# A change to a kernel

A Trainium2 kernel in raw Bass for eight cores. Each change is traced through the code before it is run; then its result is given, and at the end why.

## The inputs

From the reference program:

~~~python
D_MODEL = 1024
BATCH = 4
SEQ = 4096
DEPTH = 1
DEC_BATCH = 16
DEC_SEQ = 16
PAST_LEN = 4096
CHUNK = 64
D_MIX = D_MODEL
D_POOL = D_MIX // 2
D_CONV = D_MIX - D_POOL
POOL_WINDOWS = (2, 4, 8, 16)
N_POOL_GROUPS = len(POOL_WINDOWS)
POOL_GROUP = D_POOL // N_POOL_GROUPS
POOL_HIST = max(POOL_WINDOWS) - 1
CONV_WIDTH = 31
CONV_HIST = CONV_WIDTH - 1
D_IN = 2 * D_POOL + 3 * D_CONV
RMS_EPS = 1e-6
LN_EPS = 1e-5
kernel_name = "hymba_pool_conformer_stream"
def setup_inputs(seed: int = 0) -> dict:
    key = jax.random.key(seed)
    ks = jax.random.split(key, 16)
    f32 = jnp.float32
    nrm = lambda k, s: jax.random.normal(k, s, f32)
    return {
        'x_prompt': nrm(ks[0], (BATCH, SEQ, D_MODEL)),
        'x_sample': nrm(ks[1], (DEC_BATCH, DEC_SEQ, D_MODEL)),
        'cache_pool': nrm(ks[2], (DEPTH, DEC_BATCH, POOL_HIST, D_POOL)),
        'cache_conv': 0.5 * nrm(ks[3], (DEPTH, DEC_BATCH, CONV_HIST, D_CONV)),
        'norm_g': 1.0 + 0.05 * nrm(ks[4], (DEPTH, D_MODEL)),
        'w_in': nrm(ks[5], (DEPTH, D_MODEL, D_IN)) * D_MODEL ** -0.5,
        'pool_mix': nrm(ks[6], (DEPTH, N_POOL_GROUPS, POOL_GROUP, POOL_GROUP)) * POOL_GROUP ** -0.5,
        'pool_scale': 1.0 + 0.1 * nrm(ks[7], (DEPTH, D_POOL)),
        'dw_w': nrm(ks[8], (DEPTH, CONV_WIDTH, D_CONV)) * CONV_WIDTH ** -0.5,
        'dw_b': 0.02 * nrm(ks[9], (DEPTH, D_CONV)),
        'ln_g': 1.0 + 0.05 * nrm(ks[10], (DEPTH, D_CONV)),
        'ln_b': 0.02 * nrm(ks[11], (DEPTH, D_CONV)),
        'pw_w': nrm(ks[12], (DEPTH, D_CONV, D_CONV)) * D_CONV ** -0.5,
        'pw_b': 0.02 * nrm(ks[13], (DEPTH, D_CONV)),
        'w_out': nrm(ks[14], (DEPTH, D_MIX, D_MODEL)) * D_MIX ** -0.5,
        'final_g': 1.0 + 0.05 * nrm(ks[15], (D_MODEL,)),
    }
~~~

## The kernel

This version passes the check below. Parts that the changes do not touch are left out, as marked.

~~~python
import functools
from contextlib import ExitStack
import numpy as np
import concourse.bass as bass
import concourse.mybir as mybir
from concourse.bass_utils import run_bass_kernel_spmd
F32 = mybir.dt.float32
BF16 = mybir.dt.bfloat16
ALU = mybir.AluOpType
AF = mybir.ActivationFunctionType
class Sched:
    def __init__(self, nc):
        self.nc = nc
        self.ops = []
        self.last_w = {}
        self.readers = {}
        self.last_dma = {}
        self.cur_batch = {}
        self.batch_last = {}
        self.over = []
    def op(self, eng, fn, reads=(), writes=(), dma=None, batch=None):
        idx = len(self.ops)
        deps = set()
        for k in reads:
            if k in self.last_w:
                deps.add(self.last_w[k])
        for k in writes:
            if k in self.last_w:
                deps.add(self.last_w[k])
            deps.update(self.readers.get(k, ()))
            if k not in self.last_w:
                for new, olds in self.over:
                    if k.startswith(new):
                        for old in olds:
                            if old in self.last_w:
                                deps.add(self.last_w[old])
                            deps.update(self.readers.get(old, ()))
        same_batch = (batch is not None and self.cur_batch.get(dma) == batch)
        if dma is not None and dma in self.last_dma and not same_batch:
            deps.add(self.last_dma[dma])
        deps.discard(idx)
        self.ops.append(dict(eng=eng, fn=fn, deps=deps, dma=dma, batch=batch))
        if batch is not None:
            self.cur_batch[dma] = batch
            self.batch_last[(dma, batch)] = idx
        if dma is not None:
            self.last_dma[dma] = idx
        for k in writes:
            self.last_w[k] = idx
            self.readers[k] = set()
        for k in reads:
            self.readers.setdefault(k, set()).add(idx)
        return idx
    def emit(self, stack):
# ... lines 55 to 67 left out
        for i, o in enumerate(ops):
            need = {}
            for d in o['deps']:
                if ops[d]['batch'] is not None:
                    if o['batch'] == ops[d]['batch'] and o['dma'] == ops[d]['dma']:
                        continue
                    d = self.batch_last[(ops[d]['dma'], ops[d]['batch'])]
                sd = ops[d]['stream']
                if sd == 'pe' and o['eng'] == 'pe' and o['dma'] is None:
                    continue
                if sd not in need or pos[d] > pos[need[sd]]:
# ... lines 79 to 98 left out
        for st in cnt:
            nm = ('d_' + st[1]) if isinstance(st, tuple) else ('e_' + st)
            sems[st] = stack.enter_context(nc.semaphore(nm))
        nwait = 0
        for i, o in enumerate(ops):
            e = engs[o['eng']]
            ws = list(o['waits'])
            attach = ws.pop() if (ws and o['fn'] is not None) else None
            for d in ws:
                e.wait_ge(sems[ops[d]['stream']], val[d])
# ... lines 109 to 120 left out
NPH = 16
NQ = 4
TAU = 128
VT = 130
UT = 129
WINS = (2, 4, 8, 16)
NTAP = 31
NG = 64
GCH = 8
NCHUNK = 8
EPS_RMS = 1e-6
EPS_LN = 1e-5
NPP = 153
NHG = 4
NXA = 8
def build_program():
    nc = bass.Bass("TRN2", target_bir_lowering=False)
    def din(name, shape):
        return nc.dram_tensor(name, list(shape), F32, kind="ExternalInput").ap()
    def dout(name, shape):
        return nc.dram_tensor(name, list(shape), F32, kind="ExternalOutput").ap()
# ... lines 142 to 151 left out
    rows_d = din("rows", (1, 512))
    wt_d = din("wtab", (128, NCHUNK, 384))
    pp_d = din("pp", (128, NPP))
    id_d = din("ident", (128, 128))
# ... lines 156 to 158 left out
    vd_d = nc.dram_tensor("vdram", [NQ, 512, 4 * VT], BF16, kind="Internal").ap()
    base = (nc.sbuf_base + 63) // 64 * 64
    top = nc.sbuf_usable_end
    with ExitStack() as st:
        def at(off, name, shape, dt):
            n = 1
            for s_ in shape[1:]:
                n *= s_
            n *= 2 if dt == BF16 else 4
            off = (off + 31) // 32 * 32
            assert base + off + n <= top, (name, base + off + n, top)
            return nc.alloc_sbuf_tensor_at(name, list(shape), dt, offset=base + off), off + n
# ... lines 171 to 178 left out
        z_vs = o
        VS, o = at(o, "VS", (128, NG, VT), BF16)
        STG = {}
        for i, m in enumerate((8, 9, 10, 11)):
            STG[m], z = at(16384 + 4096 * i, "STG%d" % m, (128, 1024), F32)
        for i, m in enumerate((0, 4, 1, 5)):
            STG[m], z = at(z_win + 24576 + 4096 * i, "STG%d" % m, (128, 1024), F32)
        for i, m in enumerate((2, 6, 3, 7)):
            STG[m], z = at(z_vs + 4096 * i, "STG%d" % m, (128, 1024), F32)
        MIXC = [None, None]
        MIXC[0], z = at(z_vs, "MIXC0", (128, 4, 512), BF16)
        MIXC[1], z = at(z, "MIXC1", (128, 4, 512), BF16)
        assert z <= o
        z_u = o
        U, o = at(o, "U", (128, 4, NPH, UT), F32)
        CO, z = at(z_u, "CO", (128, NPH, 512), F32)
        assert z <= o
        z_a = o
        XA = []
        for k in range(4):
            t, o = at(o, "XA%d" % k, (128, 1024), F32)
            XA.append(t)
        HG = []
        for k in range(NHG):
            t, o = at(o, "HG%d" % k, (128, 1024), BF16)
            HG.append(t)
        THH, o = at(o, "THH", (128, 4, 64), F32)
        SGPH, o = at(o, "SGPH", (128, 4, 32), F32)
        PRODS, o = at(o, "PRODS", (128, 2, 16, NTAP), F32)
        PSA, o = at(o, "PSA", (128, 2, 32), F32)
        ONE, o = at(o, "ONE", (1, 128), F32)
        PSB, o = at(o, "PSB", (128, 2, 32), F32)
        PL, z = at(z_a, "PL", (128, 4, NPH, TAU), BF16)
        z_p = z
        PA, z = at(z, "PA", (128, NPH, UT), F32)
        PB, z = at(z, "PB", (128, NPH, UT), F32)
        o = max(o, z)
        SGC = [None, None]
        SGC[0], z = at(z_p, "SGC0", (128, 4, 512), F32)
        SGC[1], z = at(z, "SGC1", (128, 4, 512), F32)
        assert z <= o
        z_v = o
        VST = [None, None]
        VST[0], o = at(o, "VST0", (128, 4, 4, VT), BF16)
        VST[1], o = at(o, "VST1", (128, 4, 4, VT), BF16)
        TH = [None, None]
        TH[0], o = at(o, "TH0", (128, 512), F32)
        TH[1], o = at(o, "TH1", (128, 512), F32)
        SGP = [None] * 4
        SGP[2], z = at(z_v, "SGP2", (128, 512), F32)
        SGP[3], z = at(z, "SGP3", (128, 512), F32)
        SGP[0], z = at(o - 4096, "SGP0", (128, 512), F32)
        SGP[1], z = at(z, "SGP1", (128, 512), F32)
        assert z <= o
        LNOT, z = at(z_v, "LNOT", (128, 4, 512), BF16)
        LNZH, z = at(z, "LNZH", (32, 512), F32)
        ST, z = at(z, "ST", (128, 540), F32)
        assert z <= o - 4096
        assert z <= o
        z_w = o
        WT = [None] * 4
        for k in range(3):
            WT[k], o = at(o, "WT%d" % k, (128, 24, 128), BF16)
        z = z_w
        for k in range(4, NXA):
            t, z = at(z, "XA%d" % k, (128, 1024), F32)
            XA.append(t)
        XR = [None] * 4
        z = z_w
        for k in range(4):
            XR[k], z = at(z, "XR%d" % k, (128, 1024), F32)
        assert z <= o
        GB, z = at(o, "GB", (128, 1024), F32)
        WT[3], o = at(o, "WT3", (128, 24, 128), BF16)
        WTAB = [None, None]
        WTAB[0], o = at(o, "WTAB0", (128, 24, 16), F32)
        WTAB[1], o = at(o, "WTAB1", (128, 24, 16), F32)
        FGB, z = at(z_win + 24576, "FGB", (128, 1024), F32)
        ID32, o = at(o, "ID32", (128, 128), F32)
        IDB, o = at(o, "IDB", (128, 128), BF16)
        PP, o = at(o, "PP", (128, NPP), F32)
        o = (o + 31) // 32 * 32
        NEGH, o = at(o, "NEGH", (128, 4), F32)
        STAT, o = at(o, "STAT", (128, 72), F32)
        BNS, o = at(o, "BNS", (128, 17, 6), F32)
        MV, o = at(o, "MV", (128, 17, 2), F32)
        RLN, o = at(o, "RLN", (128, 17), F32)
        NMR, o = at(o, "NMR", (128, 17), F32)
        o = (o + 31) // 32 * 32
        IOT, o = at(o, "IOT", (128, 16), F32)
        CNT, o = at(o, "CNT", (128, 16), F32)
        INV, o = at(o, "INV", (128, 4, 16), F32)
        T16, o = at(o, "T16", (128, 16), F32)
        V32T, o = at(o, "V32T", (128, 4, 32), F32)
        VH, o = at(o, "VH", (128, 4, 16, 2), BF16)
        XH, o = at(o, "XH", (64, 1024), F32)
        HTH, o = at(o, "HTH", (128, 8, 64), BF16)
        US, o = at(o, "US", (128, 4, 2, 32), F32)
        VS32, o = at(o, "VS32", (128, 4, 2, 48), F32)
        PLS, o = at(o, "PLS", (128, 4, 32), BF16)
        PMW, o = at(o, "PMW", (128, 4, 128), BF16)
        z = 2048
        SGCH, o = at(o, "SGCH", (128, 4, 32), F32)
        COS, o = at(o, "COS", (128, 4, 32), F32)
        MIXPH, o = at(o, "MIXPH", (128, 4, 32), BF16)
        MIXCH, z = at(z, "MIXCH", (128, 4, 32), BF16)
        LNOTH, z = at(z, "LNOTH", (128, 4, 32), BF16)
        o_end = o
        PSB_ = [st.enter_context(nc.psum_tensor("PS%d" % s, [128, 512], F32)) for s in range(8)]
        PSH = [p.bitcast(BF16)[:] for p in PSB_]
        S = Sched(nc)
        k_win = ['WIN%d' % m for m in range(12)]
        k_u = ['U%dq%d' % (c, q) for c in range(4) for q in range(4)] + ['U%dh' % c for c in range(4)]
        k_a = ['XA%d' % k for k in range(NXA)] + ['HG%d' % k for k in range(NHG)] + ['PSA', 'PSB', 'PRS', 'ONE'] + \
            ['THH%d' % c for c in range(4)] + ['SGPH%d' % c for c in range(4)]
        k_v = ['VST%dc%d' % (s, c) for s in range(2) for c in range(4)] + ['VST0h', 'VST1h', 'TH0', 'TH1']
        k_w = ['WT%d_%d' % (s, j) for s in range(4) for j in range(8)]
        k_v0 = ['VST0c%d' % c for c in range(4)] + ['VST0h']
        k_v1 = ['VST1c%d' % c for c in range(4)] + ['VST1h']
        k_h0 = ['HT%d' % p for p in range(4)]
        for p in range(8, 16):
            S.over.append(('HT%d' % p, ['STG%d' % m for m in (8, 9, 10, 11)]))
        for m in (12, 16):
            S.over.append(('WIN%d' % m, ['STG%d' % i for i in (0, 4, 1, 5)]))
        for q in range(4):
            S.over.append(('VS%d' % q, ['STG%d' % i for i in (2, 6, 3, 7)]))
        for new, olds in (
                ('WOUT', k_win), ('PWW', k_win), ('DWB', k_win),
                ('MIXC', ['VS%d' % q for q in range(4)]), ('CO', k_u),
                ('PL', k_a), ('PA', k_a), ('PB', k_a), ('SGC', ['PA', 'PB']),
                ('SGP0', ['TH0']), ('SGP1', ['TH1']), ('SGP2', k_v0), ('SGP3', k_v0),
                ('LNOT', k_v0 + ['SGP2', 'SGP3']), ('LNZH', k_v0 + k_v1), ('XR', k_w),
                ('WT0_', ['XA%d' % k for k in range(4, NXA)]), ('WT1_', ['XA%d' % k for k in range(4, NXA)]),
                ('WT2_', ['XA%d' % k for k in range(4, NXA)]), ('WT3_', ['GB']), ('STO', k_v1),
                ('FGB', ['WIN12']),
                ('JUNKB', k_h0),
                ('MIXCH', k_h0), ('THLNO', k_h0), ('T16', [])):
            S.over.append((new, olds))
        held = set()
        cnt = dict(ps=0, hg=0, th=0, sgp=0, lt=0)
        def psum():
            while cnt['ps'] % 8 in held:
                cnt['ps'] += 1
            i = cnt['ps'] % 8
            cnt['ps'] += 1
            return i, 'PS%d' % i
        def r3(ap, a):
            return ap.rearrange("p (a b) -> p a b", a=a)
        def load(dst, src, key, chan, eng='sp', extra=()):
            S.op(eng, lambda e: e.dma_start(out=dst, in_=src), writes=[key] + list(extra), dma=chan)
        def act(out, in_, func, reads, writes, **kw):
            S.op('act', lambda e: e.activation(out=out, in_=in_, func=func, **kw), reads=reads, writes=writes)
        def tt(out, a, b, op, reads, writes, eng='dve'):
            S.op(eng, lambda e: e.tensor_tensor(out=out, in0=a, in1=b, op=op), reads=reads, writes=writes)
        def ts(out, a, s1, op0, reads, writes, s2=None, op1=None, eng='dve'):
            if op1 is None:
                S.op(eng, lambda e: e.tensor_scalar(out=out, in0=a, scalar1=s1, scalar2=None, op0=op0),
                     reads=reads, writes=writes)
            else:
                S.op(eng, lambda e: e.tensor_scalar(out=out, in0=a, scalar1=s1, scalar2=s2, op0=op0, op1=op1),
                     reads=reads, writes=writes)
        def stt(out, a, s, b, op0, op1, reads, writes):
            S.op('dve', lambda e: e.scalar_tensor_tensor(out=out, in0=a, scalar=s, in1=b, op0=op0, op1=op1),
                 reads=reads, writes=writes)
        def mm(out, lhsT, rhs, start, stop, reads, writes):
            S.op('pe', lambda e: e.matmul(out, lhsT=lhsT, rhs=rhs, start=start, stop=stop),
                 reads=reads, writes=writes)
        def tr(out, in_, ident, reads, writes):
            S.op('pe', lambda e: e.transpose(out=out, in_=in_, identity=ident), reads=reads, writes=writes)
        MU, MVB, MVA, MGP, MGC = 8, 0, 4, 12, 16
        wkey = {}
        def load_win(lo, hi, chan):
            for m in range(lo, hi):
                wkey[m] = 'WIN%d' % lo
            S.op('pool', lambda e: e.dma_start(out=WIN[:, lo:hi, :],
                                               in_=win_d[:, lo:hi].rearrange("p m k c -> p m (k c)")),
                 writes=['WIN%d' % lo], dma=chan)
        def stage_win(m, eng):
            load(STG[m][:], win_d[:, m].rearrange("p k c -> p (k c)"), 'STG%d' % m, 'w%d' % m, eng)
        def cast_win(m, eng):
            wkey[m] = 'WIN%d' % m
            S.op(eng, lambda e: e.tensor_copy(out=WIN[:, m, :], in_=STG[m][:]), reads=['STG%d' % m],
                 writes=['WIN%d' % m])
        def wk(m, k):
            return WIN[:, m, k * 128:(k + 1) * 128]
        xt_d = xp_d.rearrange("(t p) d -> p t d", p=NPH)
        def load_x(p, eng='sp'):
            s = p % NXA
            load(XA[s][:], xt_d[p], 'XA%d' % s, 'xa%d' % s, eng)
        def gain():
            S.op('dve', lambda e: e.memset(ONE[:], 1.0), writes=['ONE'])
            for hf in range(2):
                b, bk = psum()
                mm(PSB_[b][:], ONE[:], XH[0:1, hf * 512:(hf + 1) * 512], True, True, ['ONE', 'GROW'], [bk])
                S.op('dve', lambda e, b=b, hf=hf: e.tensor_copy(out=GB[:, hf * 512:(hf + 1) * 512], in_=PSB_[b][:]),
                     reads=[bk], writes=['GB'])
        hg_of = {}
        def stat(i, kind):
            c = i * 4 + kind
            return STAT[:, c:c + 1], 'ST%d' % c
        def rms(i, xt, xk, a, npart, junk, junkk):
            ss, ssk = stat(i, a)
            rs, rsk = stat(i, a + 1)
            S.op('act', lambda e: e.activation(out=junk, in_=xt, func=AF.Square, scale=1.0 / 32.0,
                                               accum_out=ss[0:npart, :]),
                 reads=[xk, 'STAT'], writes=[ssk, junkk])
            ts(ss[0:npart, :], ss[0:npart, :], EPS_RMS, ALU.add, [ssk], [ssk])
            tt(rs[0:npart, :], ss[0:npart, :], NEGH[0:npart, 0:1], ALU.pow, [ssk, 'NEGH', 'STAT'], [rsk], eng='pool')
            return rs, rsk
        def pre(p):
            n = 64 if p == 'h' else 128
            i = 16 if p == 'h' else p
            xt = XH[0:64, :] if p == 'h' else XA[p % NXA][:]
            xk = 'XH' if p == 'h' else 'XA%d' % (p % NXA)
            h = cnt['hg'] % NHG
            cnt['hg'] += 1
            rs, rsk = rms(i, xt, xk, 0, n, HG[h][0:n, :], 'HG%d' % h)
            hg_of[p] = h
            stt(HG[h][0:n, :], xt, rs[0:n, :], GB[0:n, :], ALU.mult, ALU.mult, [xk, rsk, 'GB'], ['HG%d' % h])
        def trans(p):
            n = 64 if p == 'h' else 128
            h = hg_of[p]
            b, bk = psum()
            for k in range(8):
                tr(PSH[b][:, k * n:(k + 1) * n], HG[h][0:n, k * 128:(k + 1) * 128], IDB[0:n, 0:n],
                   ['HG%d' % h, 'IDB'], [bk])
            if p == 'h':
                act(HTH[:], r3(PSH[b][:, 0:512], 8), AF.Copy, [bk], ['HTH'])
            else:
                q, pq = p // 4, p % 4
                act(HT[:, q, :, pq * 128:(pq + 1) * 128], r3(PSH[b], 8), AF.Copy, [bk], ['HT%d' % p])
        def proj(q, m):
            b, bk = psum()
            if q == 'h':
                n = 64 if m < 12 else 32
                for k in range(8):
                    mm(PSB_[b][:, 0:n], wk(m, k), HTH[:, k, 0:n], k == 0, k == 7, [wkey[m], 'HTH'], [bk])
            else:
                hk = ['HT%d' % (4 * q + j) for j in range(4)]
                for k in range(8):
                    mm(PSB_[b][:], wk(m, k), HT[:, q, k, :], k == 0, k == 7, [wkey[m]] + hk, [bk])
            return PSB_[b], bk
        def u_unit(q, c):
            acc, bk = proj(q, MU + c)
            if q == 'h':
                act(US[:, c, :, 16:32], r3(acc[:, 0:32], 2), AF.Copy, [bk], ['USn%d' % c])
                act(U[:, c, :, 0:1], acc[:, 32:64].rearrange("p (a b) -> p a b", b=2)[:, :, 1:2], AF.Copy,
                    [bk], ['U%dh' % c])
            else:
                act(U[:, c, 4 * q:4 * q + 4, 1:UT], r3(acc[:], 4), AF.Copy, [bk], ['U%dq%d' % (c, q)])
        def u_tiles(q):
            bs = [psum() for _ in range(4)]
            held.update(b for b, _ in bs)
            def tile(j, cs=(0, 1, 2, 3)):
                for c in cs:
                    for k in range(8):
                        mm(PSB_[bs[c][0]][:, j * 128:(j + 1) * 128], wk(MU + c, k),
                           HT[:, q, k, j * 128:(j + 1) * 128], k == 0, k == 7, [wkey[MU + c], 'HT%d' % (4 * q + j)],
                           [bs[c][1]])
            def out():
                for c in range(4):
                    act(U[:, c, 4 * q:4 * q + 4, 1:UT], r3(PSB_[bs[c][0]][:], 4), AF.Copy, [bs[c][1]],
                        ['U%dq%d' % (c, q)])
                    held.discard(bs[c][0])
            return tile, out
        def v_unit(q, c):
            acc, bk = proj(q, MVB + c)
            if q == 'h':
                act(THH[:, c, :], acc[:, 0:64], AF.Tanh, [bk], ['THH%d' % c], scale=0.5)
                acc2, bk2 = proj(q, MVA + c)
                stt(VS32[:, c, :, 32:48], r3(THH[:, c, 0:32], 2), 1.0, r3(acc2[:, 0:32], 2), ALU.add, ALU.mult,
                    [bk2, 'THH%d' % c], ['VSn%d' % c])
                stt(VH[:, c, :, :], THH[:, c, 32:64].rearrange("p (a b) -> p a b", b=2), 1.0,
                    acc2[:, 32:64].rearrange("p (a b) -> p a b", b=2), ALU.add, ALU.mult,
                    [bk2, 'THH%d' % c], ['VH%d' % c])
                return
            t = cnt['th'] % 2
            cnt['th'] += 1
            act(TH[t][:], acc[:], AF.Tanh, [bk], ['TH%d' % t], scale=0.5)
            acc2, bk2 = proj(q, MVA + c)
            s = q % 2
            th3, ac3 = r3(TH[t][:], 4), r3(acc2[:], 4)
            stt(VST[s][:, c, :, 2:VT], th3, 1.0, ac3, ALU.add, ALU.mult, [bk2, 'TH%d' % t], ['VST%dc%d' % (s, c)])
            v32 = V32T[:, c, :].rearrange("p (t a) -> p a t", t=2)[:, 4 * q:4 * q + 4, :]
            stt(v32, th3[:, :, 126:128], 1.0, ac3[:, :, 126:128], ALU.add, ALU.mult,
                [bk2, 'TH%d' % t], ['V32T%d_%d' % (q, c)])
        def v_halo(q):
            s = q % 2
            S.op('pool', lambda e: e.tensor_copy(out=VST[s][:, :, :, 0:2], in_=VH[:, :, 4 * q:4 * q + 4, :]),
                 reads=['VH%d' % c for c in range(4)], writes=['VST%dh' % s])
        def v_shuffle(q):
            s = q % 2
            S.op('sp', lambda e: e.dma_start(
                out=vd_d[q].rearrange("(c p) x -> p c x", p=128), in_=VST[s][:].rearrange("p c a x -> p c (a x)")),
                reads=['VST%dc%d' % (s, c) for c in range(4)] + ['VST%dh' % s], writes=['VD%d' % q], dma='vw%d' % s)
            S.op('sp', lambda e: e.dma_start(
                out=VS[32 * q:32 * q + 32, :, :],
                in_=vd_d[q].rearrange("(g j) (a x) -> (j a) g x", j=8, a=4)),
                reads=['VD%d' % q], writes=['VS%d' % q], dma='vr%d' % s)
        def add(out, a, b, rd, wr):
            tt(out, a, b, ALU.add, rd, wr)
        def pool_init():
            for t, k in ((PA, 'PA'), (PB, 'PB')):
                S.op('dve', lambda e, t=t: e.memset(t[:, :, 0:1], 0.0), writes=[k])
        def pool_group(c):
            uk = ['U%dq%d' % (c, q) for q in range(4)] + ['U%dh' % c]
            u3 = U[:, c]
            bufs = [(PA[:], 'PA'), (PB[:], 'PB')]
            items = []
            src, sk = u3, uk
            k = 1
            def level(dst, dk, src, sk, k):
                add(dst[:, k:16, :], src[:, k:16, :], src[:, 0:16 - k, :], sk, [dk])
                add(dst[:, 0:k, 1:UT], src[:, 0:k, 1:UT], src[:, 16 - k:16, 0:TAU], sk, [dk])
            def last(src, sk):
                stt(PL[:, c, :, :], src[:, :, 1:UT], 1.0 / WINS[c], u3[:, :, 1:UT], ALU.mult, ALU.subtract,
                    sk + uk, ['PL%d' % c])
                tt(T16[:], src[:, :, 1:2].rearrange("p a b -> p (a b)"), INV[:, c, :], ALU.mult,
                   sk + ['INV%d' % c], ['T16'])
                tt(PL[:, c, :, 0:1].rearrange("p a b -> p (a b)"), T16[:],
                   u3[:, :, 1:2].rearrange("p a b -> p (a b)"), ALU.subtract, ['T16'] + uk, ['PL%d' % c])
            n = 0
            while k < WINS[c]:
                dst, dk = bufs[n % 2]
                n += 1
                items.append(functools.partial(level, dst, dk, src, sk, k))
                src, sk = dst, [dk]
                k *= 2
            items.append(functools.partial(last, src, sk))
            return items
        def pool_sample():
            for m, w in enumerate(WINS):
                uk = ['USn%d' % m, 'USh%d' % m]
                us = US[:, m]
                src, sk = us, uk
                bufs = [(PSA, 'PSA'), (PSB, 'PSB')]
                k = 1
                n = 0
                lo = 16 - (w - 1)
                while k < w:
                    dst, dk = bufs[n % 2]
                    n += 1
                    lo += k
                    add(dst[:, :, lo:32], src[:, :, lo:32], src[:, :, lo - k:32 - k], sk, [dk])
                    src, sk = dst, [dk]
                    k *= 2
                assert lo == 16
                stt(r3(PLS[:, m, :], 2), src[:, :, 16:32], 1.0 / w, us[:, :, 16:32], ALU.mult, ALU.subtract,
                    sk + uk, ['PLS%d' % m])
        def gp_unit(q, c):
            acc, bk = proj(q, MGP + c)
            b, pk = psum()
            if q == 'h':
                act(SGPH[:, c, :], acc[:, 0:32], AF.Silu, [bk], ['SGPH%d' % c])
                mm(PSB_[b][:, 0:32], PMW[:, c, :], PLS[:, c, :], True, True, ['PMW', 'PLS%d' % c], [pk])
                stt(MIXPH[:, c, :], PSB_[b][:, 0:32], PP[:, c:c + 1], SGPH[:, c, :], ALU.mult, ALU.mult,
                    [pk, 'PP', 'SGPH%d' % c], ['MIXPH%d' % c])
                return
            s = cnt['sgp'] % 4
            cnt['sgp'] += 1
            act(SGP[s][:], acc[:], AF.Silu, [bk], ['SGP%d' % s])
            plq = PL[:, c, 4 * q:4 * q + 4, :].rearrange("p a b -> p (a b)")
            mm(PSB_[b][:], PMW[:, c, :], plq, True, True, ['PMW', 'PL%d' % c], [pk])
            stt(plq, PSB_[b][:], PP[:, c:c + 1], SGP[s][:], ALU.mult, ALU.mult,
                [pk, 'PP', 'SGP%d' % s], ['MIXP%d_%d' % (q, c)])
        def load_wt(ch):
            load(WTAB[ch % 2][:].rearrange("p a b -> p (a b)"), wt_d[:, ch, :], 'WTAB%d' % (ch % 2),
                 'wtab%d' % (ch % 2))
        def build_wt(ch, js=range(8)):
            s = ch % 4
            for j in js:
                act(WT[s][:, :, j * 16:(j + 1) * 16], WTAB[ch % 2][:], AF.Copy, ['PP', 'WTAB%d' % (ch % 2)],
                    ['WT%d_%d' % (s, j)], scale=PP[:, 13 + j:14 + j])
            if 7 in js and ch + 2 < NCHUNK:
                load_wt(ch + 2)
        vsk = ['VS%d' % q for q in range(4)]
        def conv_chunk(ch):
            s = ch % 4
            for hf in range(2):
                b, bk = psum()
                for gl in range(4):
                    g = ch * 8 + hf * 4 + gl
                    for bb in range(3):
                        mm(PSB_[b][:, gl * 128:(gl + 1) * 128], VS[:, g, 2 - bb:2 - bb + 128],
                           WT[s][:, (hf * 4 + gl) * 3 + bb, :], bb == 0, bb == 2,
                           vsk + ['WT%d_%d' % (s, j) for j in range(8)], [bk])
                c0 = (ch * 8 + hf * 4) * 8
                tt(CO[:, :, c0:c0 + 32], PSB_[b][:].rearrange("p (c t) -> p t c", t=16),
                   DWB[:, c0:c0 + 32].unsqueeze(1).to_broadcast([128, 16, 32]),
                   ALU.add, [bk, 'DWB'], ['CO%d_%d' % (ch, hf)])
        cok = ['CO%d_%d' % (ch, hf) for ch in range(8) for hf in range(2)]
        def conv_sample(cs):
            for c in cs:
                dw = PP[:, 21 + 31 * c:21 + 31 * c + 31]
                for s in range(2):
                    row = VS32[:, c, s, 2:33]
                    win = bass.AP(row.tensor, row.offset, [list(row.ap[0]), [1, 16], [1, NTAP]])
                    tt(PRODS[:, s], win, dw.unsqueeze(1).to_broadcast([128, 16, NTAP]), ALU.mult,
                       ['VSn%d' % c, 'VSh%d' % c, 'PP'], ['PRS'])
                S.op('dve', lambda e, c=c: e.tensor_reduce(
                    out=COS[:, c, :], in_=PRODS[:].rearrange("p s t k -> p (s t) k"),
                    axis=mybir.AxisListType.X, op=ALU.add),
                    reads=['PRS'], writes=['CS%d' % c])
                ts(COS[:, c, :], COS[:, c, :], 0.5, ALU.mult, ['CS%d' % c, 'PP'], ['CS%d' % c],
                   s2=PP[:, 4 + c:5 + c], op1=ALU.add)
        def ln_stats(q):
            for p in range(4 * q, 4 * q + 4):
                S.op('dve', lambda e, p=p: e.bn_stats(out=BNS[:, p, :], in_=CO[:, p, :]),
                     reads=cok, writes=['BNS%d' % p])
            for p in range(4 * q, 4 * q + 4):
                S.op('dve', lambda e, p=p: e.bn_aggr(out=MV[:, p, :], in_=BNS[:, p, :]),
                     reads=['BNS%d' % p], writes=['MV%d' % q])
            ln_rs(4 * q, 4, 128, 'MV%d' % q, 'RLN%d' % q, 'NMR%d' % q)
        def ln_rs(i, w, n, mk, rk, nk):
            rs, nm = RLN[0:n, i:i + w], NMR[0:n, i:i + w]
            ts(rs, MV[0:n, i:i + w, 1:2].rearrange("p a b -> p (a b)"), EPS_LN, ALU.add, [mk], [rk])
            tt(rs, rs, NEGH[0:n, 0:w], ALU.pow, [rk, 'NEGH'], [rk], eng='pool')
            stt(nm, MV[0:n, i:i + w, 0:1].rearrange("p a b -> p (a b)"), -1.0, rs, ALU.mult, ALU.mult, [mk, rk], [nk])
        def ln_apply_p(q, pq):
            p = 4 * q + pq
            act(CO[:, p, :], CO[:, p, :], AF.Identity, cok + ['RLN%d' % q, 'NMR%d' % q], ['CZ%d' % p],
                scale=RLN[:, p:p + 1], bias=NMR[:, p:p + 1])
        def ln_apply(q):
            for pq in range(4):
                ln_apply_p(q, pq)
        def lno_trans(q):
            for c in range(4):
                b, bk = psum()
                for pq in range(4):
                    tr(PSB_[b][:, pq * 128:(pq + 1) * 128], CO[:, 4 * q + pq, c * 128:(c + 1) * 128], ID32[:],
                       ['CZ%d' % (4 * q + pq), 'ID32'], [bk])
                act(LNOT[:, c, :], PSB_[b][:], AF.Silu, [bk, 'PP'], ['LNOT%d' % c],
                    scale=PP[:, 145 + c:146 + c], bias=PP[:, 149 + c:150 + c])
        def ln_h():
            b, bk = psum()
            for c in range(4):
                tr(PSB_[b][0:32, c * 128:(c + 1) * 128], COS[:, c, :], ID32[:], ['CS%d' % c, 'ID32'], [bk])
            S.op('dve', lambda e: e.bn_stats(out=BNS[0:32, 16, :], in_=PSB_[b][0:32, :]), reads=[bk], writes=['BNS16'])
            S.op('dve', lambda e: e.bn_aggr(out=MV[0:32, 16, :], in_=BNS[0:32, 16, :]), reads=['BNS16'],
                 writes=['MVh'])
            ln_rs(16, 1, 32, 'MVh', 'RLNh', 'NMRh')
            act(LNZH[:], PSB_[b][0:32, :], AF.Identity, [bk, 'RLNh', 'NMRh'], ['LNZH'],
                scale=RLN[0:32, 16:17], bias=NMR[0:32, 16:17])
        def lno_trans_h():
            b, bk = psum()
            for c in range(4):
                tr(PSB_[b][:, c * 32:(c + 1) * 32], LNZH[:, c * 128:(c + 1) * 128], ID32[0:32, 0:32],
                   ['LNZH', 'ID32'], [bk])
            for c in range(4):
                act(LNOTH[:, c, :], PSB_[b][:, c * 32:(c + 1) * 32], AF.Silu, [bk, 'PP'], ['THLNO'],
                    scale=PP[:, 145 + c:146 + c], bias=PP[:, 149 + c:150 + c])
        def pw(q):
            s = q if q == 'h' else q % 2
            n = 32 if q == 'h' else 512
            src = LNOTH if q == 'h' else LNOT
            for m in range(4):
                b, bk = psum()
                for c in range(4):
                    mm(PSB_[b][:, 0:n], PWW[:, c, m * 128:(m + 1) * 128], src[:, c, 0:n], c == 0, c == 3,
                       ['PWW', 'THLNO' if q == 'h' else 'LNOT%d' % c], [bk])
                dst = MIXCH[:, m, :] if q == 'h' else MIXC[s][:, m, :]
                sg = SGCH[:, m, :] if q == 'h' else SGC[s][:, m, :]
                stt(dst, PSB_[b][:, 0:n], PP[:, 8 + m:9 + m], sg, ALU.add, ALU.mult,
                    [bk, 'PP', ('SGCH_%d' % m if q == 'h' else 'SGC%s_%d' % (s, m))], [('MIXCH_%d' % m if q == 'h' else 'MIXC%s_%d' % (s, m))] )
        def gc_unit(q, m):
            acc, bk = proj(q, MGC + m)
            if q == 'h':
                act(SGCH[:, m, :], acc[:, 0:32], AF.Silu, [bk], ['SGCH_%d' % m])
            else:
                act(SGC[q % 2][:, m, :], acc[:], AF.Silu, [bk], ['SGC%d_%d' % (q % 2, m)])
        def load_xr(p):
            s = p % 4
            load(XR[s][:], xt_d[p], 'XR%d' % s, 'xr%d' % s, 'sp')
        def out_mm(p, nh):
            b, bk = psum()
            n = 32 if p == 'h' else 128
            for e_ in range(8):
# ... lines 656 to 664 left out
                mm(PSB_[b][0:n, :], lh, WOUT[:, e_, nh * 512:(nh + 1) * 512], e_ == 0, e_ == 7, [lk, 'WOUT'], [bk])
            xr, xk = (XH[0:32, :], 'XH') if p == 'h' else (XR[p % 4][:], 'XR%d' % (p % 4))
            tt(xr[:, nh * 512:(nh + 1) * 512], PSB_[b][0:n, :], xr[:, nh * 512:(nh + 1) * 512], ALU.add,
               [bk, xk], [xk])
        def fin(p):
            n = 32 if p == 'h' else 128
            i = 16 if p == 'h' else p
            xr, xk = (XH[0:32, :], 'XH') if p == 'h' else (XR[p % 4][:], 'XR%d' % (p % 4))
            return rms(i, xr, xk, 2, n, JUNKB[0:n, :], 'JUNKB')
        def fin2(p, rs, rsk):
            n = 32 if p == 'h' else 128
            xr, xk = (XH[0:32, :], 'XH') if p == 'h' else (XR[p % 4][:], 'XR%d' % (p % 4))
            stt(xr, xr, rs[0:n, :], FGB[0:n, :], ALU.mult, ALU.mult, [xk, rsk, 'FGB'], [xk])
            if p == 'h':
                S.op('sp', lambda e: e.dma_start(out=ys_d, in_=xr), reads=[xk], writes=['o_ys'], dma='st_s')
            else:
                S.op('sp', lambda e: e.dma_start(
                    out=yp_d.rearrange("(t p) d -> p t d", p=NPH)[p], in_=xr),
                    reads=[xk], writes=['o_yp%d' % p], dma='st%d' % (p % 4))
        def cache_in():
            load(US[:].rearrange("p c s t -> p (c s t)"), cpool_d, 'USh0', 'c_sta', 'sp',
                 ['USh%d' % c for c in range(1, 4)] + ['USn%d' % c for c in range(4)])
            load(VS32[:].rearrange("p c s t -> p (c s t)"), cconv_d, 'VSh0', 'c_stb', 'sp',
                 ['VSh%d' % c for c in range(1, 4)] + ['VSn%d' % c for c in range(4)])
            vh = ['VSh%d' % c for c in range(4)]
            ts(VS32[:], VS32[:], 2.0, ALU.mult, vh, vh + ['VSn%d' % c for c in range(4)], eng='pool')
        def state_out():
            def put(a, shape, src, scale, reads, key):
                n = 1
                for s_ in shape:
                    n *= s_
                dst = ST[:, a:a + n]
                dst = dst.rearrange("p (c t) -> p c t", c=4) if len(shape) == 2 else \
                    dst.rearrange("p (c s t) -> p c s t", c=4, s=2)
                if scale is None:
                    S.op('pool', lambda e: e.tensor_copy(out=dst, in_=src), reads=reads, writes=[key])
                else:
                    ts(dst, src, scale, ALU.mult, reads, [key], eng='pool')
            put(60, (4, 2, 15), US[:, :, :, 17:32], None, ['USn%d' % c for c in range(4)], 'STO1')
            put(300, (4, 2, 30), VS32[:, :, :, 18:48], 0.5,
                ['VSn%d' % c for c in range(4)] + ['VSh%d' % c for c in range(4)], 'STO3')
            put(0, (4, 15), U[:, :, 1:16, TAU:UT].rearrange("p c a b -> p c (a b)"), None,
                ['U%dq%d' % (c, q) for c in range(4) for q in range(4)], 'STO0')
            put(180, (4, 30), V32T[:, :, 2:32], 0.5, ['V32T%d_%d' % (q, c) for c in range(4) for q in range(4)], 'STO2')
            S.op('sp', lambda e: e.dma_start(out=st_d, in_=ST[:]), reads=['STO%d' % i for i in range(4)],
                 writes=['o_st'], dma='st_a')
        JUNKB = at(0, "JUNKB", (128, 1024), BF16)[0]
        S.op('pool', lambda e: e.memset(NEGH[:], -0.5), writes=['NEGH'])
        S.op('pool', lambda e: e.memset(STAT[:], 0.0), writes=['STAT'])
        S.op('pool', lambda e: e.iota(IOT[:], [[1, 16]], base=0, channel_multiplier=0,
                                      allow_small_or_imprecise_dtypes=True), writes=['IOT'])
        load(XH[0:1, :], ng_d, 'GROW', 'c_gb')
        load_x(0)
        load(ID32[:], id_d, 'ID32', 'c_id', 'act')
        stage_win(8, 'sp')
        stage_win(9, 'sp')
        load_x(1)
        stage_win(10, 'sp')
        stage_win(11, 'sp')
        load_x(2)
        load_x(3)
        for m in (0, 4, 1, 5, 2, 6):
            stage_win(m, 'sp')
        load_x(4)
        load_x(5)
        stage_win(3, 'sp')
        stage_win(7, 'sp')
        load_x(6)
        load_x(7)
        S.op('dve', lambda e: e.tensor_copy(out=IDB[:], in_=ID32[:]), reads=['ID32'], writes=['IDB'])
        gain()
        utile, uout = u_tiles(0)
        pre(0)
        cast_win(8, 'dve')
        cast_win(9, 'dve')
        trans(0)
        pre(1)
        utile(0, (0, 1))
        cast_win(10, 'dve')
        cast_win(11, 'dve')
        trans(1)
        pre(2)
        utile(0, (2, 3))
        trans(2)
        pre(3)
        utile(1)
        trans(3)
        utile(2)
        utile(3)
        uout()
        load_x(8)
        load_x(9)
        load(XH[:], xh_d, 'XH', 'c_xh', 'sp', ['GROW'])
        load_x(10)
        load_x(11)
        S.op('sp', lambda e: e.dma_start(out=PP[:], in_=pp_d), writes=['PP'], dma='c_pp')
        for m in (0, 4, 1, 5, 2, 6):
            cast_win(m, 'pool')
        v_unit(0, 0)
        v_unit(0, 1)
        pre(4)
        v_unit(0, 2)
        pre(5)
        cast_win(3, 'pool')
        cast_win(7, 'pool')
        utile, uout = u_tiles(1)
        trans(4)
        utile(0)
        trans(5)
        utile(1)
        pre(6)
        v_unit(0, 3)
        pre(7)
        trans(6)
        utile(2)
        trans(7)
        utile(3)
        uout()
        cache_in()
        for p in range(12, 16):
            load_x(p)
        pre(8)
        v_unit(1, 0)
        pre(9)
        v_unit(1, 1)
        pre('h')
        trans(8)
        pre(10)
        v_unit(1, 2)
        trans(9)
        trans('h')
        pre(11)
        v_unit('h', 0)
        v_unit('h', 1)
        v_unit(1, 3)
        v_unit('h', 2)
        v_unit('h', 3)
        v_halo(0)
        v_shuffle(0)
        v_halo(1)
        v_shuffle(1)
        S.op('pool', lambda e: e.dma_start(out=PMW[:], in_=pmw_d), writes=['PMW'], dma='wpm')
        load_win(12, 16, 'wgp')
        load_win(16, 20, 'wgc')
        trans(10)
        pre(12)
        trans(11)
        pre(13)
        u_unit(2, 0)
        u_unit(2, 1)
        trans(12)
        pre(14)
        u_unit(2, 2)
        trans(13)
        pre(15)
        u_unit(2, 3)
        for c in range(4):
            u_unit('h', c)
        load_wt(0)
        load_wt(1)
        trans(14)
        trans(15)
        pool_sample()
        ts(CNT[:], IOT[:], PP[:, 12:13], ALU.add, ['IOT', 'PP'], ['CNT'], s2=1.0, op1=ALU.add)
        for m, w in enumerate(WINS):
            ts(INV[:, m, :], CNT[:], float(w), ALU.min, ['CNT'], ['INV%d' % m])
            S.op('dve', lambda e, m=m: e.reciprocal(out=INV[:, m, :], in_=INV[:, m, :]),
                 reads=['INV%d' % m], writes=['INV%d' % m])
        conv_sample((0, 1))
        for c in (3, 2, 1, 0):
            u_unit(3, c)
            if c < 2:
                for i in (c, c + 2):
                    gp_unit('h', i)
                    gc_unit('h', i)
        conv_sample((2, 3))
        pool_init()
        pg = iter([x for c in (3, 2, 1, 0) for x in pool_group(c)])
        def pooling(n):
            for _ in range(n):
                f = next(pg, None)
                if f is not None:
                    f()
        pooling(1)
        v_halo(2)
        for c in range(4):
            v_unit(2, c)
            build_wt(c // 2, range(4 * (c % 2), 4 * (c % 2) + 4))
            pooling(1)
        v_shuffle(2)
        v_halo(3)
        for c in range(4):
            v_unit(3, c)
            build_wt(2 + c // 2, range(4 * (c % 2), 4 * (c % 2) + 4))
            pooling(1)
        v_shuffle(3)
        state_out()
        load(DWB[:], rows_d[0:1, :].partition_broadcast(128), 'DWB', 'c_sta')
        for q in range(4):
            gp_unit(q, 3)
            pooling(1)
        for q in range(4):
            gp_unit(q, 2)
            pooling(1)
        pooling(20)
        S.op('pool', lambda e: e.dma_start(out=PWW[:], in_=pww_d), reads=['VS3'], writes=['PWW'], dma='wpm')
        S.op('pool', lambda e: e.dma_start(out=WOUT[:], in_=wout_d), reads=['VS3'], writes=['WOUT'], dma='wgp')
        ch = 0
        for c in (1, 0):
            for q in range(4):
                conv_chunk(ch)
                gp_unit(q, c)
                if ch + 4 < NCHUNK:
                    build_wt(ch + 4)
                ch += 1
        load(FGB[:], fg_d.partition_broadcast(128), 'FGB', 'c_stb')
        for p in range(4):
            load_xr(p)
        ln_stats(0)
        for m in range(4):
            gc_unit(0, m)
        ln_apply(0)
        ln_h()
        ln_stats(1)
        for m in range(3):
            gc_unit(1, m)
        lno_trans(0)
        gc_unit(1, 3)
        pw(0)
        ln_apply_p(1, 0)
# ... lines 895 to 897 left out
        def fin_pend():
            fin2(*pend)
            if pend[0] != 'h' and pend[0] + 4 < NPH:
                load_xr(pend[0] + 4)
        for q in range(4):
            for pq in range(4):
# ... lines 904 to 909 left out
                if q < 2:
                    gc_unit(q + 2, pq)
                if p == 1:
                    lno_trans_h()
                if p == 2:
                    pw('h')
                if pq == 1 and q < 3:
                    lno_trans(q + 1)
                if pq == 2 and q < 3:
                    pw(q + 1)
                if q < 3 and pq == 0:
                    ln_apply_p(q + 1, 3)
                if q < 2 and pq == 1:
                    ln_stats(q + 2)
                if q < 2 and pq >= 2:
                    ln_apply_p(q + 2, pq - 2)
                if q < 2 and pq == 3:
                    ln_apply_p(q + 2, 2)
            if q == 1:
# ... lines 929 to 940 left out
_CACHE = {}
def _get_program():
    if 'nc' not in _CACHE:
        _CACHE['nc'], _CACHE['info'] = build_program()
    return _CACHE['nc']
def _pack_pp(inp, pos0):
    pp = np.zeros((128, NPP), np.float32)
    def col4(v):
        return np.ascontiguousarray(np.asarray(v, np.float32).reshape(4, 128).T)
# ... lines 950 to 957 left out
    pp[:, 149:153] = col4(inp['ln_b'][0])
    pp[:, 21:145] = dw.T.reshape(4, 128, NTAP).transpose(1, 0, 2).reshape(128, 4 * NTAP)
    return pp
def _wtab(dw):
    w = np.zeros((512, 96), np.float32)
    w[:, 32:32 + NTAP] = np.asarray(dw, np.float32).T
    r = np.arange(128)
    s = 4 * (r // 32) + r % 4
# ... lines 966 to 969 left out
    k = 30 + s[:, None, None] - p[None, None, :] - 16 * b[None, :, None]
    ch = 8 * g[None, :] + j[:, None]
    t = w[ch[:, :, None, None], 32 + k[:, None, :, :]]
    return np.ascontiguousarray(t.reshape(128, NCHUNK, 384))
def _channels(cache, width, at):
    out = np.zeros((128, 4, 2, width), np.float32)
    n = cache.shape[1]
    out[:, :, :, at:at + n] = cache.transpose(2, 0, 1).reshape(4, 128, 2, n).transpose(1, 0, 2, 3)
    return out.reshape(128, 8 * width)
def _rows(a, *dims):
    return a.reshape((128, 4) + dims).transpose(2, 3, 1, 0).reshape(dims + (512,))
# ... lines 981 to 998 left out
        wtab=_wtab(inp['dw_w'][0]),
# ... lines 1000 to 1010 left out
        m.update(xp=xp, xh=xh,
                 cpool=_channels(cpool[2 * c:2 * c + 2], 32, 1),
                 cconv=_channels(cconv[2 * c:2 * c + 2], 48, 2),
                 pp=_pack_pp(inp, float(s * 2048)))
# ... lines 1015 to 1035 left out
~~~

## The check

Each version is built for the chip and then run in the instruction-level simulator with its race detector on. The run must end, and the outputs must be finite and agree with the reference within bounds. A version can fail by a data race, a semaphore race, a deadlock, NaN or inf, wrong values, a read of memory that it has not written, or a refusal by the build. The simulator fills memory that was never written with NaN and refuses most reads of bytes that still belong to an earlier tile.

## Change 1, to the kernel above

~~~diff
--- before.py
+++ after.py
@@ -204,7 +204,6 @@
             HG.append(t)
         THH, o = at(o, "THH", (128, 4, 64), F32)
         SGPH, o = at(o, "SGPH", (128, 4, 32), F32)
-        PRODS, o = at(o, "PRODS", (128, 2, 16, NTAP), F32)
         PSA, o = at(o, "PSA", (128, 2, 32), F32)
         ONE, o = at(o, "ONE", (1, 128), F32)
         PSB, o = at(o, "PSB", (128, 2, 32), F32)
@@ -232,7 +231,7 @@
         assert z <= o
         LNOT, z = at(z_v, "LNOT", (128, 4, 512), BF16)
         LNZH, z = at(z, "LNZH", (32, 512), F32)
-        ST, z = at(z, "ST", (128, 540), F32)
+        ST, z = at(max(z, z_v + 6144), "ST", (128, 540), F32)
         assert z <= o - 4096
         assert z <= o
         z_w = o
@@ -249,10 +248,13 @@
             XR[k], z = at(z, "XR%d" % k, (128, 1024), F32)
         assert z <= o
         GB, z = at(o, "GB", (128, 1024), F32)
+        z = o
         WT[3], o = at(o, "WT3", (128, 24, 128), BF16)
-        WTAB = [None, None]
-        WTAB[0], o = at(o, "WTAB0", (128, 24, 16), F32)
-        WTAB[1], o = at(o, "WTAB1", (128, 24, 16), F32)
+        PRODS, z = at(z, "PRODS", (128, 2, 16, NTAP), F32)
+        WTAB = [None] * 4
+        for k in range(3):
+            WTAB[k], o = at(o, "WTAB%d" % k, (128, 24, 16), F32)
+        WTAB[3], z = at(z_v + 4160, "WTAB3", (128, 24, 16), F32)
         FGB, z = at(z_win + 24576, "FGB", (128, 1024), F32)
         ID32, o = at(o, "ID32", (128, 128), F32)
         IDB, o = at(o, "IDB", (128, 128), BF16)
@@ -289,7 +291,7 @@
         S = Sched(nc)
         k_win = ['WIN%d' % m for m in range(12)]
         k_u = ['U%dq%d' % (c, q) for c in range(4) for q in range(4)] + ['U%dh' % c for c in range(4)]
-        k_a = ['XA%d' % k for k in range(NXA)] + ['HG%d' % k for k in range(NHG)] + ['PSA', 'PSB', 'PRS', 'ONE'] + \
+        k_a = ['XA%d' % k for k in range(NXA)] + ['HG%d' % k for k in range(NHG)] + ['PSA', 'PSB', 'ONE'] + \
             ['THH%d' % c for c in range(4)] + ['SGPH%d' % c for c in range(4)]
         k_v = ['VST%dc%d' % (s, c) for s in range(2) for c in range(4)] + ['VST0h', 'VST1h', 'TH0', 'TH1']
         k_w = ['WT%d_%d' % (s, j) for s in range(4) for j in range(8)]
@@ -307,9 +309,9 @@
                 ('MIXC', ['VS%d' % q for q in range(4)]), ('CO', k_u),
                 ('PL', k_a), ('PA', k_a), ('PB', k_a), ('SGC', ['PA', 'PB']),
                 ('SGP0', ['TH0']), ('SGP1', ['TH1']), ('SGP2', k_v0), ('SGP3', k_v0),
-                ('LNOT', k_v0 + ['SGP2', 'SGP3']), ('LNZH', k_v0 + k_v1), ('XR', k_w),
+                ('LNOT', k_v0 + ['SGP2', 'SGP3']), ('WTAB3', k_v1), ('LNZH', k_v0 + k_v1 + ['WTAB3']), ('XR', k_w),
                 ('WT0_', ['XA%d' % k for k in range(4, NXA)]), ('WT1_', ['XA%d' % k for k in range(4, NXA)]),
-                ('WT2_', ['XA%d' % k for k in range(4, NXA)]), ('WT3_', ['GB']), ('STO', k_v1),
+                ('WT2_', ['XA%d' % k for k in range(4, NXA)]), ('WT3_', ['GB', 'PRS']), ('PRS', ['GB']), ('STO', k_v1),
                 ('FGB', ['WIN12']),
                 ('JUNKB', k_h0),
                 ('MIXCH', k_h0), ('THLNO', k_h0), ('T16', [])):
@@ -541,16 +543,15 @@
             mm(PSB_[b][:], PMW[:, c, :], plq, True, True, ['PMW', 'PL%d' % c], [pk])
             stt(plq, PSB_[b][:], PP[:, c:c + 1], SGP[s][:], ALU.mult, ALU.mult,
                 [pk, 'PP', 'SGP%d' % s], ['MIXP%d_%d' % (q, c)])
+        wslot = (0, 1, 2, 0, 1, 2, 3, 0)
         def load_wt(ch):
-            load(WTAB[ch % 2][:].rearrange("p a b -> p (a b)"), wt_d[:, ch, :], 'WTAB%d' % (ch % 2),
-                 'wtab%d' % (ch % 2))
+            i = wslot[ch]
+            load(WTAB[i][:].rearrange("p a b -> p (a b)"), wt_d[:, ch, :], 'WTAB%d' % i, 'wtab%d' % i)
         def build_wt(ch, js=range(8)):
-            s = ch % 4
+            s, i = ch % 4, wslot[ch]
             for j in js:
-                act(WT[s][:, :, j * 16:(j + 1) * 16], WTAB[ch % 2][:], AF.Copy, ['PP', 'WTAB%d' % (ch % 2)],
+                act(WT[s][:, :, j * 16:(j + 1) * 16], WTAB[i][:], AF.Copy, ['PP', 'WTAB%d' % i],
                     ['WT%d_%d' % (s, j)], scale=PP[:, 13 + j:14 + j])
-            if 7 in js and ch + 2 < NCHUNK:
-                load_wt(ch + 2)
         vsk = ['VS%d' % q for q in range(4)]
         def conv_chunk(ch):
             s = ch % 4
@@ -767,77 +768,71 @@
         pre(5)
         cast_win(3, 'pool')
         cast_win(7, 'pool')
+        trans(4)
+        trans(5)
+        v_unit(0, 3)
+        pre(6)
+        pre(7)
+        for p in range(12, 14):
+            load_x(p)
         utile, uout = u_tiles(1)
-        trans(4)
+        trans(6)
         utile(0)
-        trans(5)
         utile(1)
-        pre(6)
-        v_unit(0, 3)
-        pre(7)
-        trans(6)
+        pre(8)
+        trans(7)
+        pre(9)
+        for p in range(14, 16):
+            load_x(p)
+        cache_in()
         utile(2)
-        trans(7)
         utile(3)
         uout()
-        cache_in()
-        for p in range(12, 16):
-            load_x(p)
-        pre(8)
+        trans(8)
+        pre('h')
         v_unit(1, 0)
-        pre(9)
+        trans(9)
+        pre(10)
+        pre(11)
         v_unit(1, 1)
-        pre('h')
-        trans(8)
-        pre(10)
-        v_unit(1, 2)
-        trans(9)
         trans('h')
-        pre(11)
+        trans(10)
+        pre(12)
+        pre(13)
         v_unit('h', 0)
         v_unit('h', 1)
-        v_unit(1, 3)
-        v_unit('h', 2)
-        v_unit('h', 3)
-        v_halo(0)
-        v_shuffle(0)
-        v_halo(1)
-        v_shuffle(1)
+        trans(11)
         S.op('pool', lambda e: e.dma_start(out=PMW[:], in_=pmw_d), writes=['PMW'], dma='wpm')
         load_win(12, 16, 'wgp')
         load_win(16, 20, 'wgc')
-        trans(10)
-        pre(12)
-        trans(11)
-        pre(13)
-        u_unit(2, 0)
-        u_unit(2, 1)
-        trans(12)
         pre(14)
-        u_unit(2, 2)
-        trans(13)
-        pre(15)
-        u_unit(2, 3)
+        v_unit('h', 2)
+        v_unit('h', 3)
         for c in range(4):
             u_unit('h', c)
+        v_halo(0)
+        v_shuffle(0)
+        u_unit(2, 0)
+        trans(12)
+        u_unit(2, 1)
+        pre(15)
+        trans(13)
+        u_unit(2, 2)
         load_wt(0)
         load_wt(1)
+        load_wt(2)
         trans(14)
+        u_unit(2, 3)
         trans(15)
+        v_unit(1, 2)
         pool_sample()
         ts(CNT[:], IOT[:], PP[:, 12:13], ALU.add, ['IOT', 'PP'], ['CNT'], s2=1.0, op1=ALU.add)
         for m, w in enumerate(WINS):
             ts(INV[:, m, :], CNT[:], float(w), ALU.min, ['CNT'], ['INV%d' % m])
             S.op('dve', lambda e, m=m: e.reciprocal(out=INV[:, m, :], in_=INV[:, m, :]),
                  reads=['INV%d' % m], writes=['INV%d' % m])
-        conv_sample((0, 1))
-        for c in (3, 2, 1, 0):
-            u_unit(3, c)
-            if c < 2:
-                for i in (c, c + 2):
-                    gp_unit('h', i)
-                    gc_unit('h', i)
-        conv_sample((2, 3))
+        u_unit(3, 3)
+        u_unit(3, 2)
         pool_init()
         pg = iter([x for c in (3, 2, 1, 0) for x in pool_group(c)])
         def pooling(n):
@@ -846,18 +841,33 @@
                 if f is not None:
                     f()
         pooling(1)
+        v_unit(1, 3)
+        v_halo(1)
+        v_shuffle(1)
+        pooling(1)
+        u_unit(3, 1)
+        u_unit(3, 0)
+        pooling(1)
         v_halo(2)
         for c in range(4):
             v_unit(2, c)
+            gp_unit('h', c)
+            gc_unit('h', c)
             build_wt(c // 2, range(4 * (c % 2), 4 * (c % 2) + 4))
+            if c % 2:
+                load_wt(3 + c // 2)
             pooling(1)
         v_shuffle(2)
         v_halo(3)
         for c in range(4):
             v_unit(3, c)
+            conv_sample((c,))
             build_wt(2 + c // 2, range(4 * (c % 2), 4 * (c % 2) + 4))
             pooling(1)
         v_shuffle(3)
+        load_wt(5)
+        load_wt(7)
+        load_wt(6)
         state_out()
         load(DWB[:], rows_d[0:1, :].partition_broadcast(128), 'DWB', 'c_sta')
         for q in range(4):
~~~

### Trace

1. The diff, hunk by hunk.
 - `PRODS` (3968 B) leaves the `z_a` area.
 - `ST` gets a floor of `z_v + 6144`.
 - `PRODS` moves onto the start of `WT[3]`/`GB`. `WTAB` grows to four slots, with slot 3 at `z_v + 4160` inside `VST[1]`.
 - `PRS` leaves `k_a`. The `over` table gains `WTAB3`, `PRS`, and entries for `LNZH` and `WT3_`.
 - `wslot = (0, 1, 2, 0, 1, 2, 3, 0)`; `build_wt` no longer reloads.
 - The main sequence is reordered: `trans`/`pre`/`load_x`, the `'h'` units, `v_unit(1, 2)` and `v_unit(1, 3)`, `u_unit(3, c)`, and the places of `gp_unit('h', c)` and `conv_sample`.

2. `ST` and `WTAB3`. `VST0` is 4·4·130·2 = 4160 B, so `VST1` is 4160..8320 from `z_v`. `LNOT` is 0..4096, `LNZH` 4096..6144, and `ST` 6144..8304, under `o - 4096` = 8320. `WTAB3` is 4160..5696, disjoint from `ST` and from `SGP3` (2048..4096). Its first write finds `('WTAB3', k_v1)` and so waits for the `vw1` DMA of `v_shuffle(3)`. `LNZH` waits for the readers of `WTAB3`, which are the activations of `build_wt(6)`. These overlaps are covered.

3. Table slots. Loads 0, 1, 2 go to slots 0, 1, 2. `load_wt(3 + c // 2)` runs at c=1 (chunk 3, slot 0, after `build_wt(0)` is complete) and at c=3 (chunk 4, slot 1, after `build_wt(1)`). Then 5→slot 2 after build 2, 7→slot 0 after build 3, 6→slot 3. The shared keys `WTAB%d` order each reload after its readers, and every build finds its own chunk.

4. HG and XA rotation. Slots in `pre` order: 6→2, 7→3, 8→0, 9→1, h→2, 10→3, 11→0, 12→1, 13→2, 14→3, 15→0. Each is preceded by the `trans` of the former holder: `trans(6)` before `pre('h')`, `trans(9)` before `pre(12)`, `trans('h')` before `pre(13)`, `trans(11)` before `pre(15)`. `load_x(12)` into XA4 follows `pre(4)`, and `load_x(14)` follows `pre(6)`. In `u_tiles(1)` four banks are held and `trans` uses the other four. `held` is cleared by `uout()` before the next `v_unit`.

5. Space. `PL` ends at 16384 from `z_a`, `PA` at 24640, `PB` at 32896. The old end of `PSB` was 31104, so `max(o, z)` was already set by `PB` and removing `PRODS` saves nothing. Growth is the one extra slot, 1536 B. Part of the allocation is left out, so no total can be formed.

6. Bytes in the `z_a` area now: XA0..3 0..16384, HG 16384..24576, `THH` 24576..25600, `SGPH` 25600..26112, `PSA` ..26368, `ONE` ..26880, `PSB` ..27136. `PB` covers 24640..32896, so it contains all of `SGPH`. The table has `('PB', k_a)`, which acts only on the first write of `PB`. No entry is headed `SGPH`.

7. Does every use of `SGPH` still come before `PB`? Formerly `gp_unit('h', i)` ran before `pool_init()`. Now the order is `pool_init()`, `pooling(1)`, `v_unit(1, 3)`, `pooling(1)`, `u_unit(3, 1)`, `u_unit(3, 0)`, `pooling(1)`, then in the loop `v_unit(2, 0)`, `gp_unit('h', 0)`. For c=3 the items are k=1 into PA, k=2 into PB, k=4 reading PB into PA, k=8 into PB, then `last`. So the third item reads `PB` on VectorE, just before `act(SGPH[:, c, :], acc[:, 0:32], AF.Silu, ...)` is issued on ScalarE.

8. Is that ScalarE write ordered after the VectorE read by some other path? `SGPH0` depends only on its PSUM bank and has no earlier readers. Banks, counting back from the acc of `gp_unit('h', 0)`: v20 second, v20 first, u30, u31, v13 second, v13 first, u32, u33. The reused bank is that of `u_unit(3, 3)`, whose reader is ScalarE. Earlier ScalarE work: the tanh of `v_unit(2, 0)` uses TH0 and waits for the `stt` of `v_unit(1, 2)`, which precedes `pool_init`. The activations of `u_unit(3, 1)` and `u_unit(3, 0)` write fresh U keys. Earlier PE work reuses older banks still: v20 second takes the bank of the eighth before it, allocated before `u_unit(3, 3)` and so read before the pooling. None waits for the k=2 or k=4 item.

9. Do the bytes meet? `SGPH` c=0 is 25600..25728, that is `PB` offset 960..1088, fp32 elements 240..271, in rows 1 and 2 of 129. The k=4 item reads `src[:, 0:16 - k, :]`, rows 0..11, so it reads these bytes. The k=2 item writes rows 2..15 through `dst[:, k:16, :]` and rows 0..1 through the other add, so that write is unordered too. Two engines touch the same SBUF bytes with no semaphore between them. Even if the timing were kind, row data of the window-16 sum would be overwritten on later trips.

10. `PRODS` on `WT[3]`. In the v_unit(3) loop, c=2 runs `conv_sample((2,))` and then `build_wt(3, range(0, 4))`. c=3 runs `conv_sample((3,))` and then `build_wt(3, range(4, 8))`. `PRS` is already in `last_w`, so `over` is not consulted, and `PRODS` (bytes 0..3968 of `WT3`) is written over the finished `WT3_0..3`.

11. Is step 10 a race as well? The `stt` of `v_unit(3, 3)` waits for its tanh, issued after the c=2 builds on ScalarE, which the Trainium skill describes as strict FIFO. The c=3 build waits for the `PRS` readers, and `conv_chunk(3)` waits for `WT3_4..7`. So these accesses are ordered, but the content is lost: the low halves of fp32 products read as bf16 have an all-ones exponent about once in 256. With 992 products on each of 128 partitions, NaN or inf would enter `CO` through chunk 3, if the simulator did not first refuse that read of bytes that belong to `PRODS`.

12. Weighing. Two certain faults stand. The `SGPH`/`PB` conflict comes first, in the v_unit(2) loop, and no wait orders it on any schedule. The overwritten `WT3` shows only at `conv_chunk(3)`. The builder's printed asserts hold. The forecast is a data race between the ScalarE write of `SGPH` and the VectorE accesses of `PB`, with the overwritten `WT3` behind it if the race were missed.

Verdict before the run: it fails with a data race (chance of passing: 2 in 100).

### Result

The version failed with a data race.

~~~text
RaceCondition: Single-core race (core 0)
WRITE(SGPH_74) without proper synchronization with prior op READ(PB_80) which is DVE instruction #96, but this WRITE is only synchronized with DVE instructions through #64.
Prior Instruction I-1152 : DVE TensorTensor wait:S[e_dve]>=70 out=[dt.float32@PA_79_set+516:[[2064, 128], [1, 1548]]] in=[dt.float32@PB_80_set+516:[[2064, 128], [1, 1548]], dt.float32@PB_80_set:[[2064, 128], [1, 1548]]] op=AluOpType.add  update:S[e_dve]++1
Current Instruction I-1188 : ACT Activation wait:S[e_pe]>=66 out=[dt.float32@SGPH_74_set:[[128, 128], [1, 32]]] in=[dt.float32@PS1_set:[[512, 128], [1, 32]], 0, 1, 0] func=ActivationFunctionType.Silu  update:S[e_act]++1
~~~

## Trying a fix

Steps 6 to 9 found it: I-1188 writes SGPH_74 with DVE seen only to #64, while #96 (I-1152) reads PB_80. SGPH needs bytes free then; COS, written only later, serves without growth. Step 10's PRODS slip needs all products before WT3 is built.

~~~diff
--- before.py
+++ after.py
@@ -204,5 +204,4 @@
             HG.append(t)
         THH, o = at(o, "THH", (128, 4, 64), F32)
-        SGPH, o = at(o, "SGPH", (128, 4, 32), F32)
         PSA, o = at(o, "PSA", (128, 2, 32), F32)
         ONE, o = at(o, "ONE", (1, 128), F32)
@@ -282,4 +281,5 @@
         z = 2048
         SGCH, o = at(o, "SGCH", (128, 4, 32), F32)
+        SGPH = at(o, "SGPH", (128, 4, 32), F32)[0]
         COS, o = at(o, "COS", (128, 4, 32), F32)
         MIXPH, o = at(o, "MIXPH", (128, 4, 32), BF16)
@@ -293,5 +293,5 @@
         k_u = ['U%dq%d' % (c, q) for c in range(4) for q in range(4)] + ['U%dh' % c for c in range(4)]
         k_a = ['XA%d' % k for k in range(NXA)] + ['HG%d' % k for k in range(NHG)] + ['PSA', 'PSB', 'ONE'] + \
-            ['THH%d' % c for c in range(4)] + ['SGPH%d' % c for c in range(4)]
+            ['THH%d' % c for c in range(4)]
         k_v = ['VST%dc%d' % (s, c) for s in range(2) for c in range(4)] + ['VST0h', 'VST1h', 'TH0', 'TH1']
         k_w = ['WT%d_%d' % (s, j) for s in range(4) for j in range(8)]
@@ -315,4 +315,5 @@
                 ('FGB', ['WIN12']),
                 ('JUNKB', k_h0),
+                ('CS', ['SGPH%d' % c for c in range(4)]),
                 ('MIXCH', k_h0), ('THLNO', k_h0), ('T16', [])):
             S.over.append((new, olds))
@@ -862,5 +863,6 @@
         for c in range(4):
             v_unit(3, c)
-            conv_sample((c,))
+            if c < 2:
+                conv_sample((2 * c, 2 * c + 1))
             build_wt(2 + c // 2, range(4 * (c % 2), 4 * (c % 2) + 4))
             pooling(1)
~~~

`SGPH` leaves `PB` for the bytes of `COS`. All four `gp_unit('h', c)` precede the first `conv_sample`, and the new `CS` entry orders the reuse. The four samples now finish in program order before `build_wt(3)`, whose `WT3_` entry waits for `PRS`. The end of the allocation stays where it was. The remaining risk is another fault of the large reordering that the first race hid, or a use of `COS` in left-out lines; neither looks likely. Chance of passing: 88 in 100.

The patched version passed the check.

The run passed, so the race is gone and no hidden fault showed; the patched version was not run on a chip. Moving `SGPH` onto `COS` cures the overlap with `PB`. The `conv_sample` hunk was not tested alone, so its need is not proven by a run. It gives up the spread of one sample per `v_unit(3, c)`. Running `gp_unit('h', c)` before `pool_init()` would also mend the `SGPH` fault.

## Why change 1 failed

The `over` entry `('PB', k_a)` acts only while `PB` has no entry in `last_w`, which is at the `pool_init()` memset. In the passing kernel every `SGPH` use came earlier, so it protected them. The deciding rule is the code's key table.

A chip would be harmed: the Trainium skill's architecture page calls unsynced access to the same memory a real hazard. Even in program order, `SGPH1` lands between the k=8 write of `PB` and the `last` that reads it.

The trace in hindsight. The forecast was right. Steps 6 to 8 decided it: the byte map, the single-use `('PB', k_a)` entry, and the search for a wait. Step 11 counts too many products: the `build_wt(3, range(4, 8))` that follows the last `conv_sample` writes columns 64 to 127 of each row of `WT3` again, so 512 of the 992 products on a partition survive. Read as bf16, their bytes would still be expected to hold NaN or inf.

The second fault (steps 10 and 11), `PRODS` written over finished `WT3_0..3`, is real in the code, but no run showed it, since the race stopped the failing version first. The patched version does not have it: the four samples run in pairs at c=0 and c=1 of the `v_unit(3, c)` loop, so every `PRS` write precedes `build_wt(3)`.

To carry over. When a use of an overlaid buffer is moved past the first write of the buffer laid over it, check that the shared bytes hold nothing that is still to be read, and that the dependency table orders the moved use against the accesses before it and after it. An entry applied only at a key's first write does not protect later ones, and an entry in the new direction alone orders the write but does not save data that it overwrites.
